# Fourier phase: PE transposes of the position results rebuilt as paired 64-row half transposes over four PSUM banks

A Trainium2 kernel in Tile, reviewed for correctness before it was run.

## The reference

~~~python
import math
import jax, jax.numpy as jnp
from jax import lax
import numpy as np
D_MODEL = 1024
BATCH = 1
SEQ = 2048
DEPTH = 2
DEC_BATCH = 1
DEC_SEQ = 512
PAST_LEN = 128
HEAD_DIM = 64
N_HEADS = D_MODEL // HEAD_DIM
N_KV_HEADS = N_HEADS // 4
GROUP = N_HEADS // N_KV_HEADS
ATTN_WIDTH = N_HEADS * HEAD_DIM
KV_WIDTH = N_KV_HEADS * HEAD_DIM
ATTN_IN_WIDTH = 2 * ATTN_WIDTH + 2 * KV_WIDTH
WINDOW = 128
BLOCK = 128
NUM_BUCKETS = 32
MAX_DISTANCE = 128
N_FGROUPS = 4
FGROUP_CH = D_MODEL // N_FGROUPS
FOURIER_WIDTH = D_MODEL
RMS_EPS = 1e-6
N_MIXERS = 2
N_ATTN_LAYERS = (DEPTH + 1) // 2
N_FOURIER_LAYERS = DEPTH // 2
kernel_name = "hybrid_window_gqa_fnet_encoder"
def rmsnorm(x, g):
    xf = x.astype(jnp.float32)
    inv = lax.rsqrt(jnp.mean(xf * xf, axis=-1, keepdims=True) + RMS_EPS)
    return (xf * inv * g.astype(jnp.float32)).astype(x.dtype)
def t5_bucket_np(rel):
    half = NUM_BUCKETS // 2
    n = -rel
    ret = (n < 0).astype(np.int32) * half
    n = np.abs(n)
    max_exact = half // 2
    is_small = n < max_exact
    large = max_exact + (np.log(np.maximum(n, 1) / max_exact) / math.log(MAX_DISTANCE / max_exact)
                         * (half - max_exact)).astype(np.int32)
    large = np.minimum(large, half - 1)
    return (ret + np.where(is_small, n, large)).astype(np.int32)
def band_windows(t, nb):
    b = t.shape[0]
    tp = jnp.pad(t, ((0, 0), (BLOCK, BLOCK), (0, 0), (0, 0)))
    tb = tp.reshape(b, nb + 2, BLOCK, t.shape[2], t.shape[3])
    return jnp.concatenate([tb[:, :-2], tb[:, 1:-1], tb[:, 2:]], axis=2)
def banded_gqa_with_sink(q, k, v, rel_bias, sink):
    b, s = q.shape[0], q.shape[1]
    nb = s // BLOCK
    qb = q.reshape(b, nb, BLOCK, N_KV_HEADS, GROUP, HEAD_DIM)
    kw = band_windows(k, nb)
    vw = band_windows(v, nb)
    qi = np.arange(BLOCK)[:, None]
    kj = np.arange(3 * BLOCK)[None, :]
    rel = kj - BLOCK - qi
    band = np.abs(rel) <= WINDOW
    kpos = (np.arange(nb)[:, None] - 1) * BLOCK + np.arange(3 * BLOCK)[None, :]
    valid = (kpos >= 0) & (kpos < s)
    mask = jnp.asarray(band[None, :, :] & valid[:, None, :])
    bucket = jnp.asarray(t5_bucket_np(rel))
    bias = rel_bias.astype(jnp.float32)[bucket]
    bias = jnp.transpose(bias, (2, 0, 1)).reshape(N_KV_HEADS, GROUP, BLOCK, 3 * BLOCK)
    scale = HEAD_DIM ** -0.5
    scores = jnp.einsum('bnqhgd,bnkhd->bnhgqk', qb, kw).astype(jnp.float32) * scale + bias
    scores = jnp.where(mask[None, :, None, None, :, :], scores, -jnp.inf)
    sk = sink.astype(jnp.float32).reshape(N_KV_HEADS, GROUP)[None, None, :, :, None, None]
    m = jnp.maximum(jnp.max(scores, axis=-1, keepdims=True), sk)
    p = jnp.exp(scores - m)
    denom = jnp.sum(p, axis=-1, keepdims=True) + jnp.exp(sk - m)
    p = p / denom
    o = jnp.einsum('bnhgqk,bnkhd->bnqhgd', p, vw.astype(jnp.float32))
    return o.reshape(b, s, ATTN_WIDTH).astype(q.dtype)
def attention_layer(x, g, w_in, w_out, sink, rel_bias):
    b, s, _ = x.shape
    h = rmsnorm(x, g)
    z = h @ w_in
    q = z[..., :ATTN_WIDTH].reshape(b, s, N_HEADS, HEAD_DIM)
    k = z[..., ATTN_WIDTH:ATTN_WIDTH + KV_WIDTH].reshape(b, s, N_KV_HEADS, HEAD_DIM)
    v = z[..., ATTN_WIDTH + KV_WIDTH:ATTN_WIDTH + 2 * KV_WIDTH].reshape(b, s, N_KV_HEADS, HEAD_DIM)
    gate = z[..., ATTN_WIDTH + 2 * KV_WIDTH:]
    o = banded_gqa_with_sink(q, k, v, rel_bias, sink)
    return x + (o * jax.nn.silu(gate)) @ w_out
def fourier_layer(x, g, w_gate, w_out):
    b, s, d = x.shape
    h = rmsnorm(x, g)
    hg = h.astype(jnp.float32).reshape(b, s, N_FGROUPS, FGROUP_CH)
    f = jnp.fft.fftn(hg, axes=(1, 3), norm="ortho").real
    f = f.reshape(b, s, d).astype(x.dtype)
    gate = h @ w_gate
    return x + (f * jax.nn.silu(gate)) @ w_out
def trunk(x, rel_bias, attn_norm, attn_w_in, attn_w_out, attn_sink,
          fourier_norm, fourier_w_gate, fourier_w_out, final_norm):
    for i in range(DEPTH):
        j = i // N_MIXERS
        if i % N_MIXERS == 0:
            x = attention_layer(x, attn_norm[j], attn_w_in[j], attn_w_out[j], attn_sink[j], rel_bias)
        else:
            x = fourier_layer(x, fourier_norm[j], fourier_w_gate[j], fourier_w_out[j])
    return rmsnorm(x, final_norm)
def setup_inputs(seed: int = 0) -> dict:
    key = jax.random.key(seed)
    ks = jax.random.split(key, 12)
    f32 = jnp.float32
    return {
        "x_prompt": jax.random.normal(ks[0], (BATCH, SEQ, D_MODEL), f32),
        "x_sample": jax.random.normal(ks[1], (DEC_BATCH, DEC_SEQ, D_MODEL), f32),
        "rel_bias": 0.5 * jax.random.normal(ks[2], (NUM_BUCKETS, N_HEADS), f32),
        "attn_norm": 1.0 + 0.02 * jax.random.normal(ks[3], (N_ATTN_LAYERS, D_MODEL), f32),
        "attn_w_in": jax.random.normal(ks[4], (N_ATTN_LAYERS, D_MODEL, ATTN_IN_WIDTH), f32) * D_MODEL ** -0.5,
        "attn_w_out": jax.random.normal(ks[5], (N_ATTN_LAYERS, ATTN_WIDTH, D_MODEL), f32) * ATTN_WIDTH ** -0.5,
        "attn_sink": 0.5 * jax.random.normal(ks[6], (N_ATTN_LAYERS, N_HEADS), f32),
        "fourier_norm": 1.0 + 0.02 * jax.random.normal(ks[7], (N_FOURIER_LAYERS, D_MODEL), f32),
        "fourier_w_gate": jax.random.normal(ks[8], (N_FOURIER_LAYERS, D_MODEL, FOURIER_WIDTH), f32) * D_MODEL ** -0.5,
        "fourier_w_out": jax.random.normal(ks[9], (N_FOURIER_LAYERS, FOURIER_WIDTH, D_MODEL), f32) * FOURIER_WIDTH ** -0.5,
        "final_norm": 1.0 + 0.02 * jax.random.normal(ks[10], (D_MODEL,), f32),
    }
def reference(x_prompt, x_sample, rel_bias, attn_norm, attn_w_in, attn_w_out, attn_sink,
              fourier_norm, fourier_w_gate, fourier_w_out, final_norm):
    y_prompt = trunk(x_prompt, rel_bias, attn_norm, attn_w_in, attn_w_out, attn_sink,
                     fourier_norm, fourier_w_gate, fourier_w_out, final_norm)
    y_sample = trunk(x_sample, rel_bias, attn_norm, attn_w_in, attn_w_out, attn_sink,
                     fourier_norm, fourier_w_gate, fourier_w_out, final_norm)
    return (y_prompt, y_sample)
_drawn_inputs = setup_inputs
def setup_inputs(seed=0):
    import zlib
    import numpy as np
    out = dict(_drawn_inputs(seed))
    spreads = {}
    factors = {'attn_norm': 8.0, 'attn_sink': 8.0, 'fourier_norm': 36.032, 'final_norm': 8.532}
    for name, (base, spread) in spreads.items():
        noise = np.random.default_rng([zlib.crc32(name.encode()), seed]).standard_normal(out[name].shape)
        drawn = base * np.exp(spread * noise) if base else spread * noise
        out[name] = __import__('jax').numpy.asarray(drawn.astype(out[name].dtype))
    for name, factor in factors.items():
        out[name] = (out[name] * factor).astype(out[name].dtype)
    return out
~~~

## The kernel before

This version passed the check below.

Parts that the change does not touch are left out, as marked.

~~~python
import math
from collections import namedtuple
from contextlib import ExitStack
import concourse.bass as bass
from concourse import mybir
from concourse.masks import make_identity
from concourse._compat import with_exitstack
F32 = mybir.dt.float32
F32R = mybir.dt.float32r
BF16 = mybir.dt.bfloat16
I32 = mybir.dt.int32
AF = mybir.ActivationFunctionType
ALU = mybir.AluOpType
PSUM = bass.MemoryType.PSUM
ISSUE = mybir.DependencyInfo(mybir.DependencyClass.NoSync, mybir.DependencyReason.DATA)
DRAM = bass.MemoryType.DRAM
P = 128
D = 1024
SEQ = 2048
DEC = 512
T = SEQ + DEC
KD = D // P
NH = 16
HD = 64
EPS = 1e-6
WARM = 10
BIG = 2.0 ** 100
LINE = 512
LATE = (8, 9)
AGAIN = (0, 10, 11, 12)
CH = 512
CHUNKS = [(2048, SEQ, T), (0, 0, SEQ), (512, 0, SEQ), (1024, 0, SEQ), (1536, 0, SEQ)]
# ... lines 33 to 37 left out
):
    nc = tc.nc
    PE, ACT, DVE, POOL, SP = nc.tensor, nc.scalar, nc.vector, nc.gpsimd, nc.sync
    cpool = ctx.enter_context(tc.tile_pool(name="cpool", bufs=1))
    main = ctx.enter_context(tc.tile_pool(name="main", bufs=1))
    xp = ctx.enter_context(tc.tile_pool(name="xp", bufs=1))
    wstack = ctx.enter_context(ExitStack())
    wp = wstack.enter_context(tc.tile_pool(name="wp", bufs=1, side="right"))
    dram = ctx.enter_context(tc.tile_pool(name="dram", bufs=1, space=DRAM))
    pstack = ctx.enter_context(ExitStack())
    banks = [pstack.enter_context(tc.tile_pool(name="psum", bufs=4, space=PSUM))]
    ident = cpool.tile([P, P], F32, name="ident")
    make_identity(nc, ident)
    mhalf = cpool.tile([P, 8], F32, name="mhalf")
    POOL.memset(mhalf, -0.5)
    g0s = cpool.tile([P, KD], F32, name="g0s")
    x1d = dram.tile([T, D], F32, name="x1d")
    s2d = [dram.tile([n, D], F32, name=f"s2d{i}") for i, n in enumerate((SEQ, DEC))]
    odd = dram.tile([3, 2, P, D], F32, name="odd")
    gsd = dram.tile([4, P, D], F32, name="gsd")
    wsd = [dram.tile([P, 2, D], F32R, name=f"wsd{i}") for i in range(28)]
    evd = dram.tile([3, 2, P, D], F32, name="evd")
    sumd = [[dram.tile([P, 2, 512], F32, name=f"sumd{r}_{k}") for k in range(4)] for r in range(2)]
    b21d = [dram.tile([P, 2, 512], F32R, name=f"b21d{k}") for k in range(4)]
    fbd = [dram.tile([P, 2, 512], F32R, name=f"fbd{k}") for k in range(KD)]
    ftd = {w: [dram.tile([P, 2, 512], F32R, name=f"f{w}d{k}") for k in range(4)] for w in ("T1", "T2", "T3", "N4")}
    god = {k1: [dram.tile([P, D], F32, name=f"god{k1}_{i}") for i in range(2)] for k1 in (7, 3, 5)}
    def bank(name):
        return banks[-1].tile([P, 512], F32, tag="bank", name=name)
    def xtile(shape, dtype, name):
        return xp.tile(shape, dtype, align_bytes=LINE, tag="x", bufs=4, name=name)
    def htile(shape, dtype, name):
        return main.tile(shape, dtype, align_bytes=LINE, tag="hT", bufs=8, name=name)
    def inv_rms(ss, n, name, place=lambda ins: None):
        inv = main.tile([P, 8], F32, tag="inv", bufs=2, name=name)
        place(DVE.tensor_scalar(inv[:, :n], ss[:, :n], 1.0 / D, EPS, ALU.mult, ALU.add))
        POOL.tensor_tensor(inv[:, :n], inv[:, :n], mhalf[:, :n], ALU.pow)
        return inv
    def matmul3(out, a, b, start, stop, more=False):
        for i, j in ((0, 0), (0, 1), (1, 0)):
            pe(PE.matmul(out, a[i], b[j], start=start and i + j == 0, stop=stop and i == 1, skip_group_check=more))
# ... lines 79 to 85 left out
    def load_w(c, n, name, lo_engine=None, late=None, w32=None):
        w = wp.tile([P, 2, D], F32R, align_bytes=LINE, tag="w", bufs=4, name=f"w{name}")
# ... lines 88 to 110 left out
    def after(ins, anchor):
        if anchor is not None:
            tc.add_manual_dep(ins.ins, anchor.ins.name, ISSUE, reason="issue order")
    def seq(engine, ins):
        after(ins, chain.get(engine))
        chain[engine] = ins
        return ins
    def pe(ins):
        return seq(PE, ins) if PE in chain else ins
    def attention_phase():
        with ExitStack() as es:
            ap = es.enter_context(tc.tile_pool(name="attn", bufs=1))
            spsum = es.enter_context(tc.tile_pool(name="spsum", bufs=1, space=PSUM))
            stage.append(lambda name: wp.tile([P, D], F32, align_bytes=LINE, tag="uT", bufs=8, name=name))
            stage.append(lambda name: xtile([P, D], F32, name))
            def stats(c):
                tok, lo_t, hi_t = CHUNKS[c]
                nt = min(640, hi_t - tok) // P
                ss = main.tile([P, 8], F32, tag="ss", bufs=2, name=f"ss{c}")
# ... lines 130 to 144 left out
            def spread(c, inv, place=None):
                tok, lo_t, hi_t = CHUNKS[c]
                nt = min(640, hi_t - tok) // P
                if c:
                    invb = ap.tile([P, 640], F32, tag="invb", name=f"invb{c}")
                else:
                    invb = main.tile([P, 512], F32, tag="xr", bufs=3, name=f"invb{c}")
# ... lines 152 to 159 left out
            def make_h(c, invb, between={}):
# ... lines 161 to 163 left out
                for k in range(KD):
                    if invb is None:
                        if k % 2 == 0:
                            xk2 = wp.tile([P, 2, CH], F32, align_bytes=LINE, tag="uT", bufs=8, name=f"xk{c}_{k}")
# ... lines 168 to 174 left out
                    h = main.tile([P, 2, CH], F32R, align_bytes=LINE, tag="hT", bufs=8, name=f"h{c}_{k}")
# ... lines 176 to 184 left out
                    if n > CH:
                        if k % 4 == 0:
                            hl = ap.tile([P, 4, 2, P], F32R, align_bytes=LINE, tag="qab", bufs=2, name=f"hl{c}_{k}")
# ... lines 188 to 195 left out
            g0r = ap.tile([KD, P], F32, tag="tmp", bufs=2, name="g0r")
# ... lines 197 to 208 left out
            wk = wp.tile([P, 2, D], F32R, align_bytes=LINE, tag="w", bufs=4, name="wk0_0")
# ... lines 210 to 212 left out
            def piece(i):
                t, c0, c1 = parts[i]
                if wk2[t] is None:
                    wk2[1] = (
                        wp.tile([P, 2, D], F32R, align_bytes=LINE, tag="w", bufs=4, name="wk0_1"),
# ... lines 218 to 231 left out
            def bias_rows():
                rowd = dram.tile([NH, 512], F32, name="rowd")
                rb = ap.tile([33, NH], F32, tag="tmp", bufs=2, name="rb")
                DVE.memset(rb[32:33], 1.0)
                after(SP.dma_start(rb[:32], rel_bias), last_x[0])
                rbs = cpool.tile([33, 2, NH], F32R, name="rbs")
                oh = ap.tile([33, 512], F32, tag="s", bufs=2, name="oh")
                after(SP.dma_start(oh, onehot), last_x[0])
                ohr = ap.tile([33, 512], F32R, tag="tmp", bufs=2, name="ohr")
# ... lines 241 to 246 left out
                brow = ap.tile([NH, 512], F32, tag="tmp", bufs=2, name="brow")
                DVE.tensor_copy(brow, bp[:NH])
                POOL.dma_start(rowd, brow)
                sk = ap.tile([P, NH], F32, tag="sk", name="sk")
# ... lines 251 to 254 left out
            for i in range(4):
                spt.append(spsum.tile([P, 512], F32, name=f"spt{i}"))
# ... lines 257 to 259 left out
            kall = ap.tile([P, 4, 2, 768], F32R, align_bytes=LINE, name="kwin")
# ... lines 261 to 267 left out
            def kv_proj(c, hs, halo, norms=None, early=None):
# ... lines 269 to 285 left out
                wk = early or [load_w(c, 8 + t, f"k{c}_{t}", DVE) for t in range(2)]
                def wslice(w, k, c0, n):
                    hi, lo = w[k // 4]
                    ks = slice((k % 4) * 256 + c0, (k % 4) * 256 + c0 + n)
                    return hi[:, ks], lo[:, ks]
                def cols(h, c0, n):
                    return h[0][:, c0 : c0 + n], h[1][:, c0 : c0 + n]
                kps = [spt[1 + t][:, :n] for t in range(2)]
# ... lines 294 to 296 left out
                if halo:
# ... lines 298 to 300 left out
                    kh = ap.tile([P, 256], F32, tag="tmp", bufs=2, name=f"kh{c}")
# ... lines 302 to 318 left out
                for i0 in range(0, len(blocks), 4):
# ... lines 320 to 328 left out
                    for i, (src, c0, b) in enumerate(group):
                        v = ap.tile([P, 4, 2, HD], F32R, align_bytes=LINE, tag="v", bufs=6, name=f"v{c}_{b}")
                        vp = ps[i].rearrange("p (g d) -> p g d", g=4)
                        sc = 0.5
                        if inv is not None:
                            sc = ap.tile([P, 1], F32, tag="vsc", bufs=2, name=f"vsc{c}_{b}")
# ... lines 335 to 349 left out
            def qg_proj(c, p, hs, res, invb=None):
# ... lines 351 to 364 left out
                def evac_q():
                    ps = scaled(st["psq"], invb, f"q{p}")
                    qab = ap.tile([P, 2, CH], F32R, align_bytes=LINE, tag="qab", bufs=2, name=f"qab{c}_{p}")
# ... lines 368 to 371 left out
                def evac_g():
                    ps = scaled(st["psg"], invb, f"g{p}")
                    th = ap.tile([P, CH], F32, tag="tmp", bufs=2, name=f"th{c}_{p}")
                    seq(ACT, ACT.activation(th, ps, AF.Tanh, scale=0.5))
                    s = ap.tile([P, CH], F32, tag="s", bufs=2, name=f"s{c}_{p}")
# ... lines 377 to 388 left out
            def attention(c, p, res, uTs):
# ... lines 390 to 392 left out
                def start(behind=None):
                    bt = ap.tile([P, 2, 386], F32, tag="bias", bufs=2, name=f"b{c}_{p}")
# ... lines 395 to 400 left out
                    uT = wp.tile([P, 2, CH], F32R, align_bytes=LINE, tag="uT", bufs=8, name=f"uT{c}_{p}")
# ... lines 402 to 433 left out
                def biased(b, j):
                    e0, e1 = edges(b)
                    ps = st.pop(("ps", b, j))
                    s = st[b, j] = ap.tile([P, 388], F32, tag="S", bufs=5, name=f"S{c}_{p}_{b}_{j}")
# ... lines 438 to 458 left out
                def transp(b, second):
                    gb, k0, k1 = span(b)
                    ss = [st.pop((b, j)) for j in range(2)]
                    if not second:
                        st["pts"] = ap.tile([P, 2, 2, 3, 2, P], F32R, align_bytes=LINE, tag="pt", bufs=1, name=f"pts{c}_{p}_{b}")
# ... lines 464 to 498 left out
                def out_evac(b):
                    ps = st.pop("av").rearrange("p (b h q) -> p b h q", b=2, h=2)
                    t2 = ap.tile([64, 2, 2, P], F32, tag="t2", bufs=1, name=f"t2{c}_{p}_{b}")
# ... lines 502 to 506 left out
                    else:
                        o, eng = ap.tile([P, 2, P], F32, tag="o", bufs=2, name=f"o{c}_{p}_{b}"), POOL
# ... lines 509 to 524 left out
            def out_proj(c, uTs):
# ... lines 526 to 542 left out
                def residual(half, i, place=None):
                    if place is None:
                        place = main.tile([P, 512], F32, tag="xr", bufs=3, name=f"xr{c}_{half}_{i}")
# ... lines 546 to 550 left out
                def places():
                    t = ap.tile([P, 6, 512], F32, align_bytes=LINE, tag="pt", bufs=1, name=f"xrl{c}")
# ... lines 553 to 603 left out
            def out_sums(k):
                rows = []
                def load():
                    for r in (k, k + 4):
# ... lines 608 to 610 left out
                        rows.append(t)
                def sums(two):
                    (b11, b12), (b21, b22) = ((t[:, 0], t[:, 1]) for t in rows)
                    if two:
# ... lines 615 to 634 left out
            AT = (1, 4, 6, 9, 13, 17, 18, 20, 23, 26, 27, 32, 33)
            EXTRA = {c: dict(zip(AT, gate_sums(c - 1) + out_sums(c - 1))) for c in range(1, 5)}
# ... lines 637 to 642 left out
            def ahead():
                def transform():
                    t = ready["table"] = ap.tile([P, 640], F32, tag="invb", name="chan32")[:, :512]
# ... lines 646 to 670 left out
            AHEAD = ahead()
# ... lines 672 to 677 left out
            for c in range(len(CHUNKS)):
# ... lines 679 to 729 left out
                for n in range(17):
# ... lines 731 to 750 left out
                    if old:
                        old[0].transp(older[0], 0)
                    if new:
                        for j in range(2):
                            new[0].biased(one, j)
                        new[0].scores(two, spt[2:])
                    if old:
                        old[0].transp(older[1], 1)
                    if n == 15:
                        for j in range(2):
                            new[0].biased(two, j)
                    if old:
                        for b in older:
                            old[0].parts(b)
                    if new:
                        for j in range(2):
                            new[0].exps(one, j)
                    if split and c:
                        split()
                        split = None
                    if new:
                        if n < 15:
                            for j in range(2):
                                new[0].biased(two, j)
                        while late:
                            late.pop()()
                        new[0].divide(one, 0, False)
                        for j in range(2):
                            new[0].exps(two, j)
                        new[0].divide(one, 1, on_act == one)
                        for j in range(2):
                            new[0].divide(two, j, j and on_act == two)
                    for i in range(quota[2 * n] if n < 15 else 18 - n):
                        (work or op).pop(0)()
# ... lines 785 to 797 left out
                    for i in range(half):
                        (work or op).pop(0)()
                chain.pop(PE)
                if c == len(CHUNKS) - 1:
                    for i in range(2):
# ... lines 803 to 806 left out
    def fourier_phase(tail):
        with ExitStack() as es:
            fp = es.enter_context(tc.tile_pool(name="four", bufs=1, reuse_waits="tile"))
            psum2 = es.enter_context(tc.tile_pool(name="psum2", bufs=3, space=PSUM, side="right", reuse_waits="tile"))
            gb = fp.tile([P, D], F32, tag="gb", bufs=1, name="g1b")
            mir = fp.tile([P, 8], I32, name="mir")
            def left(shape, dtype, name):
                return fp.tile(shape, dtype, align_bytes=LINE, tag="L", bufs=20, name=name)
            def right(shape, dtype, name):
                return zp.tile(shape, dtype, align_bytes=LINE, tag="R", bufs=16, name=name)
            ch = ready["chan"]
            def zt(name):
                return right([P, D], F32, name)
            def split(t, src, lo_engine=DVE):
                ACT.copy(t[:, 0], src)
                for cs in (slice(0, 256), slice(256, 512)) if lo_engine is POOL else (slice(0, 512),):
                    lo_engine.tensor_tensor(t[:, 1, cs], src[:, cs], f32(t[:, 0, cs]), ALU.subtract)
                return t[:, 0], t[:, 1]
            def split_T(src, name, flip=False):
                out = []
                for hf in range(2):
                    ps = bank(f"tr{name}_{hf}")
                    for k in range(4):
                        c0 = (hf * 4 + k) * P
                        PE.transpose(ps[:, k * P : (k + 1) * P], src[:, c0 : c0 + P], ident)
                    t = main.tile([P, 2, 512], F32R, align_bytes=LINE, tag="hT", bufs=8, name=f"tT{name}_{hf}")
                    src4 = ps.rearrange("p (k q) -> p k q", k=4)
                    if flip:
                        src4 = src4[:, :, ::-1]
                    hi, lo = (t[:, i].rearrange("p (k q) -> p k q", k=4) for i in range(2))
                    ACT.copy(hi, src4)
                    DVE.tensor_tensor(lo, src4, f32(hi), ALU.subtract)
                    for k in range(4):
                        out.append((t[:, 0, k * P : (k + 1) * P], t[:, 1, k * P : (k + 1) * P]))
                return out
            def sumsq(src, name, place=lambda ins: None):
                ss = main.tile([P, 8], F32, tag="ss", bufs=2, name=f"ss{name}")
                junk = fp.tile([P, 512], F32, tag="c12", bufs=1, name=f"jk{name}").bitcast(BF16)
                ACT.activation(junk, src, AF.Square, accum_out=ss[:, 0:1])
                return inv_rms(ss, 1, f"inv{name}", place)
            class Pair:
# ... lines 848 to 854 left out
                def norms(self, i):
                    xt = self.x[i]
                    inv = sumsq(xt, f"b{self.ts[i]}")
                    after(DVE.scalar_tensor_tensor(xt, xt, inv[:, 0:1], gb, ALU.mult, ALU.mult), last_z[0])
                def turn(self, i, hf):
                    name = f"b{self.ts[i]}_{hf}"
                    ps = bank(f"tr{name}")
                    for k in range(4):
                        c0 = (k * 2 + hf) * P
                        PE.transpose(ps[:, k * P : (k + 1) * P], self.x[i][:, c0 : c0 + P], ident)
                    self.ps[i, hf] = ps
                    if (i, hf) != (1, 0):
                        self.A[i, hf] = self.own(ps, name)
                def own(self, src, name):
                    t = htile([P, 2, 512], F32R, f"tT{name}")
                    ACT.copy(t[:, 0], src)
                    DVE.tensor_tensor(t[:, 1], src, f32(t[:, 0]), ALU.subtract)
                    return t[:, 0], t[:, 1]
                def odd(self):
# ... lines 874 to 876 left out
                def sums(self, i):
                    ps, F = self.ps, self.F
                    if i in (1, 4):
                        self.pair = xtile([P, 2, 512], F32, f"s{i}_{self.n}")
                    out = F[i] = self.pair[:, i in (2, 3)]
                    if i % 2:
                        ACT.copy(out, ps[1, 0])
# ... lines 884 to 892 left out
                def z(self, hf):
                    t = self.ts[0]
                    if hf == 0:
                        self.zs[0] = zt(f"z{t}")
                    ps = bank(f"z{t}_{hf}")
                    for gg in range(2):
                        gs = slice((hf * 2 + gg) * P, (hf * 2 + gg + 1) * P)
                        for kk in range(2):
                            a = self.A[0, kk]
# ... lines 902 to 909 left out
                def z_odd_even(self):
                    t = self.ts[1]
                    self.zs[1] = zt(f"z{t}")
                    for g in range(4):
                        ps = bank(f"z{t}_{g}")
                        for odd, m in enumerate((self.S[1], self.diff)):
                            to = ps[:, odd * 256 : odd * 256 + 256].rearrange("p (a n) -> p a n", a=2)
                            for part in range(2):
# ... lines 918 to 926 left out
            last_z, last_c = [None], [None]
            def prod(out, a, b, ks, first):
                for k in ks:
                    cs = slice(k * P, (k + 1) * P)
# ... lines 931 to 938 left out
            def gates(pr, hooks):
                n, A, S = pr.n, pr.A, pr.S
                W = psum2.tile([P, 512], F32, tag="acc", name=f"W{n}")
                Z = psum2.tile([P, 512], F32, tag="acc", name=f"Z{n}")
                X = psum2.tile([P, 512], F32, tag="acc", name=f"X{n}")
# ... lines 944 to 946 left out
                def silu(c, i, half):
                    th = main.tile([P, 512], F32, tag="xr", bufs=3, name=f"gt{pr.ts[i]}_{half}")
# ... lines 949 to 970 left out
                c12 = fp.tile([P, 512], F32, tag="c12", bufs=1, name=f"c12_{n}")
# ... lines 972 to 1037 left out
            banks.append(es.enter_context(tc.tile_pool(name="psum3", bufs=5, space=PSUM, reuse_waits="tile")))
            zp = es.enter_context(tc.tile_pool(name="zp", bufs=1, side="right", reuse_waits="tile"))
# ... lines 1040 to 1095 left out
            gfb = fp.tile([P, D], F32, tag="gb", bufs=1, name="gfb")
# ... lines 1097 to 1114 left out
            def halves_of(name, gr, gs, hf):
                out = []
                for i, g in enumerate((gr, gs)):
                    if g is not None:
                        t = main.tile([P, 2, 512], F32R, align_bytes=LINE, tag="hT", bufs=8, name=f"g{name}_{hf}_{i}")
# ... lines 1120 to 1125 left out
            def position(name, tab, gr, gs, tiles, loads=None, parts=None, between=None, later=None):
                s2s, tb = loads or position_loads(name, tab, tiles)
                cs, sn, ns = [(tb[:, 2 * i], tb[:, 2 * i + 1]) for i in range(3)]
                bp = bank(f"B{name}")
                us = [zt(f"u{name}_{i}") for i in range(len(tiles))]
                for hf in range(2):
                    if hf and between:
                        between()
                    ts = parts[hf] if parts and parts[hf] else halves_of(name, gr, gs, hf)
                    def acc(out, tabs, c0, n):
                        for i, (w, t) in enumerate(zip(tabs, ts)):
                            v = [
                                t[:, part].rearrange("p (g c) -> p g c", g=2)[:, :, c0 : c0 + n]
                                for part in range(2)
                            ]
                            matmul3(out, w, v, i == 0, i == len(ts) - 1)
                    a = bank(f"A{name}_{hf}")[:, :260].rearrange("p (g c) -> p g c", g=2)
                    acc(a, (cs, ns), 0, 130)
                    b = bp[:, hf * 256 : hf * 256 + 256].rearrange("p (g c) -> p g c", g=2)
                    acc(b, (sn, cs), P, P)
                    uv = [u.rearrange("p (g c) -> p g c", g=4)[:, 2 * hf : 2 * hf + 2] for u in us]
                    ACT.copy(uv[0][:, :, 0 : P + 1], a[:, :, 0 : P + 1])
                    re, im = uv[0][:, :, 1:P], b[:, :, 1:P]
# ... lines 1149 to 1153 left out
                    last_b[0] = DVE.tensor_tensor(re, re, im, ALU.subtract)
                for u, s2 in zip(us, s2s):
                    if later is None:
                        DVE.tensor_tensor(u, u, s2, ALU.mult)
                    else:
                        later.append(lambda u=u, s2=s2: after(DVE.tensor_tensor(u, u, s2, ALU.mult), last_c[0]))
                return list(zip(us, tiles))
            def out_rows(r):
                dst, off = (y_prompt, 0) if r[0] < SEQ else (y_sample, SEQ)
# ... lines 1163 to 1171 left out
            def finish(uT, r):
                r0 = r[0]
                x2 = residual(r)
                for half in range(2):
                    ps = psum2.tile([P, 512], F32, tag="acc", name=f"fo{r0}_{half}")
# ... lines 1177 to 1180 left out
                normed(x2, r)
            class Outs:
                def __init__(self, k1, us):
                    self.n, self.us, self.ps, self.A, self.F, self.S, self.x2 = k1, us, {}, {}, {}, {}, None
                def load(self):
                    self.x2 = [residual(r) for u, r in self.us]
                def turn(self, i, hf):
                    u, r = self.us[i]
                    ps = bank(f"tr{self.n}_{i}{hf}")
                    for k in range(4):
                        c0 = (hf * 4 + k) * P
                        PE.transpose(ps[:, k * P : (k + 1) * P], u[:, c0 : c0 + P], ident)
                    v = ps.rearrange("p (k q) -> p k q", k=4)
                    self.ps[i, hf] = v[:, :, ::-1] if r[2] is not None else v
                def own(self, i, hf):
                    t = htile([P, 2, 512], F32R, f"tT{self.n}_{i}{hf}")
                    hi, lo = (t[:, j].rearrange("p (k q) -> p k q", k=4) for j in range(2))
                    ACT.copy(hi, self.ps[i, hf])
                    DVE.tensor_tensor(lo, self.ps[i, hf], f32(hi), ALU.subtract)
                    self.A[i, hf] = t[:, 0], t[:, 1]
                def sums(self, i):
                    ps, F = self.ps, self.F
                    if i in (1, 4):
                        self.pair = left([P, 2, 512], F32, f"F{i}_{self.n}")
                    out = F[i] = self.pair[:, i in (2, 3)].rearrange("p (k q) -> p k q", k=4)
                    if i % 2:
                        ACT.copy(out, ps[1, 0])
# ... lines 1208 to 1211 left out
                        4: lambda: (ps[0, 1], F[2], ALU.subtract),
                    }[i]()
                    DVE.tensor_tensor(out, a, b, op)
                    t = (right if i < 3 else htile)([P, 2, 512], F32R, f"S{i}_{self.n}")
                    self.S[i] = split(t, self.pair[:, i in (2, 3)])
                def operands(self):
                    self.turn(0, 0)
                    self.own(0, 0)
                    self.turn(1, 0)
                    self.turn(1, 1)
                    self.sums(1)
                    self.sums(2)
                    self.turn(0, 1)
                    self.sums(4)
                    self.own(0, 1)
                    self.sums(3)
                    self.own(1, 1)
                def products(self, hooks, last=False):
                    A, S, four = self.A, self.S, range(4)
                    (xa, xb), q = self.x2, (slice(0, 512), slice(512, 1024))
                    W = psum2.tile([P, 512], F32, tag="acc", name=f"Wo{self.n}")
                    Z = psum2.tile([P, 512], F32, tag="acc", name=f"Zo{self.n}")
                    def add(t, half, ps):
                        DVE.tensor_tensor(t[:, q[half]], t[:, q[half]], ps, ALU.add)
                    prod(W, A[0, 0], wo[0:4], four, True)
                    add(xa, 0, W)
                    hooks[0]()
                    prod(Z, S[1], ft["T1"], four, True)
                    add(xb, 1, Z)
                    def third():
                        prod(W, S[2], ft["T2"], four, False)
                        add(xa, 1, W)
                    hooks[1](third)
                    prod(Z, S[4], wo[12:16], four, False)
                    add(xa, 1, Z)
                    X = psum2.tile([P, 512], F32, tag="acc", name=f"Xo{self.n}")
                    prod(X, A[0, 1], wo[4:8], four, True)
                    add(xa, 0, X)
                    hooks[2]()
                    if not last:
                        normed(xa, self.us[0][1])
                    else:
                        ya, yb = zt("ya"), zt("yb")
                        turned = DVE.tensor_tensor(ya, xa, gfb, ALU.mult)
                        inv = sumsq(xa, "fa", lambda ins: after(ins, turned))
                        scaled = ACT.activation(ya, ya, AF.Copy, scale=inv[:, 0:1])
                        SP.dma_start(out_rows(self.us[0][1]), ya)
                    prod(W, S[3], ft["T3"], four, False)
                    add(xb, 1, W)
                    if not last:
                        prod(W, A[1, 1], ft["N4"], four, False)
                        add(xb, 0, W)
                        normed(xb, self.us[1][1])
                        return
                    ss = main.tile([P, 8], F32, tag="ss", bufs=2, name="ssl")
                    junk = fp.tile([P, 512], F32, tag="c12", bufs=1, name="jkl").bitcast(BF16)
                    def square(cs, i):
                        return ACT.activation(junk[:, cs], xb[:, cs], AF.Square, accum_out=ss[:, i : i + 1])
                    def weigh(cs, prev):
                        ins = DVE.tensor_tensor(yb[:, cs], xb[:, cs], gfb[:, cs], ALU.mult)
                        after(ins, prev)
                        return ins
                    after(square(q[1], 0), scaled)
                    add(xb, 0, W)
                    prev = None
                    for half in range(2):
                        cs = slice(half * 256, half * 256 + 256)
                        V = bank(f"Vo{half}")[:, :256]
                        prod(V, A[1, 1], [(w[0][:, cs], w[1][:, cs]) for w in ft["N4"]], four, True)
                        prev = DVE.tensor_tensor(xb[:, cs], xb[:, cs], V, ALU.add)
                        square(cs, 1 + half)
                        if not half:
                            prev = weigh(q[1], prev)
                            sums = DVE.tensor_scalar(ss[:, 0:1], ss[:, 0:1], 1.0 / D, EPS, ALU.mult, ALU.add)
                            after(sums, prev)
                        else:
                            after(prev, sums)
                    mean = DVE.scalar_tensor_tensor(ss[:, 1:2], ss[:, 1:2], 1.0 / D, ss[:, 0:1], ALU.mult, ALU.add)
                    after(mean, prev)
                    weigh(slice(0, 256), mean)
                    inv = main.tile([P, 8], F32, tag="inv", bufs=2, name="invl")
                    DVE.scalar_tensor_tensor(inv[:, 0:1], ss[:, 2:3], 1.0 / D, ss[:, 1:2], ALU.mult, ALU.add)
                    POOL.tensor_tensor(inv[:, 0:1], inv[:, 0:1], mhalf[:, 0:1], ALU.pow)
                    out = out_rows(self.us[1][1])
                    for i, on_act in ((0, False), (3, True), (2, False), (1, False)):
                        cs = slice(i * 256, i * 256 + 256)
                        if on_act:
                            ACT.activation(yb[:, cs], yb[:, cs], AF.Copy, scale=inv[:, 0:1])
# ... lines 1300 to 1305 left out
            def f_sums(w, place):
                for k in range(4):
                    t = place([P, 2, 512], F32R, f"f{w}_{k}")
                    SP.dma_start(f32(t), f32(ftd[w][k]))
                    ft[w].append((t[:, 0], t[:, 1]))
            def pair(k1, R, base):
                if k1 == 0 or 2 * k1 == R:
                    return [(base + k1, R, None)]
                return [(base + k1, R, None), (base + R - k1, R, k1 if R == 16 else 0)]
            pend = []
            def step(*positions):
                new = [t for p in positions for t in position(*p)]
                if pend:
                    finish(*pend.pop(0))
                new = [(split_T(u, f"u{r[0]}", r[2] is not None), r) for u, r in new]
                for f in pend:
                    finish(*f)
                pend[:] = new
            def sample(k1, ids, g_place, s2_places, tb_place):
                name, tiles = f"s{k1}", pair(k1, 4, SEQ)
                gl = []
                for i, place in zip(ids, g_place):
# ... lines 1328 to 1333 left out
            POOL.dma_start(mir, mirror)
            first, early, wo, w32f, products = [], [], [], [], []
            def f_load(k):
                if k < 4:
# ... lines 1338 to 1345 left out
            def f_split(k):
                for kk in range(2):
                    t = left([P, 2, 512], F32R, f"wo{2 * k + kk}")
                    src = w32f[k][:, kk]
                    tc.keep_in_program_order(ACT.copy(t[:, 0], src))
                    DVE.tensor_tensor(t[:, 1], src, f32(t[:, 0]), ALU.subtract)
                    wo.append((t[:, 0], t[:, 1]))
            def turn_first(i):
                u, r = first[i]
                pend.append((split_T(u, f"u{r[0]}", r[2] is not None), r))
            one = sample(1, (2, 3), (xtile, xtile), (xtile, left), htile)
            gates(pairs[-1], {
                0: [lambda: f_load(0)],
                1: [lambda: f_load(1), lambda: early.append(sample(0, (0,), (left,), (xtile,), left))],
                2: [lambda: f_load(2), lambda: early.append(sample(2, (1,), (left,), (xtile,), left))],
                3: [lambda: first.extend(position(*one, later=products)), lambda: f_load(3)],
                4: [lambda: [f() for f in products], lambda: f_load(4)],
                5: [lambda: turn_first(0), lambda: f_load(5)],
                6: [lambda: turn_first(1)],
            })
            new = position(*early[0])
            f_split(4)
            new += position(*early[1])
            f_split(5)
            for k in (6, 7):
                f_load(k)
            for k in (6, 7):
                f_split(k)
            finish(*pend.pop(0))
            new = [(split_T(u, f"u{r[0]}", r[2] is not None), r) for u, r in new]
            finish(*pend.pop(0))
            pend += new
            G = {}
            w0, w2 = [], []
            for i, l in enumerate((w0, w2)):
                for a in range(3):
                    t = zt(f"ev{a}_{i}")
# ... lines 1383 to 1385 left out
            A, S = ALU.add, ALU.subtract
# ... lines 1387 to 1391 left out
            def emit(*ks):
                step(*((f"p{k1}", k1, *G[k1], pair(k1, 16, 0)) for k1 in ks))
            e, g4r = pm(w0[0], w0[2], "e0")
            f, g4s = pm(w0[1], w0[3], "f0")
# ... lines 1396 to 1409 left out
            for a in range(4):
                for i, l in enumerate((pc, qs)):
                    if a == 3:
                        l.append(kept[2 + i])
# ... lines 1414 to 1439 left out
            for k1 in (7, 3, 5):
                for t, g in zip(god[k1], G[k1]):
                    ACT.dma_start(t, g)
            o = Outs(6, position("p6", 6, *G[6], pair(6, 16, 0), None, p6))
            f_sums("T1", right)
            f_sums("T2", right)
            finish(*pend.pop(0))
            o.operands()
            finish(*pend.pop(0))
            o.load()
            def reads(k1):
# ... lines 1451 to 1457 left out
            for k1, k2 in ((1, 7), (7, 3), (3, 5), (5, None)):
# ... lines 1459 to 1465 left out
                def transform(third):
                    if not ft["N4"]:
                        f_sums("N4", left)
                    nxt["o"] = Outs(k1, position(name, k1, *gl, tiles, (nxt["s"], tb), nxt["p"], third))
                def turns():
                    nxt["o"].operands()
                    nxt["o"].load()
# ... lines 1473 to 1509 left out
def layout(x_prompt, x_sample, rel_bias, attn_norm, attn_w_in, attn_w_out, attn_sink,
# ... lines 1511 to 1519 left out
    w_in = np.concatenate([cols(w[:, :1024]), wide(w[:, 1024:1280]), wide(w[:, 1280:1536]), cols(w[:, 1536:])], axis=0)
    def halves(a):
        return a.reshape(4, 2, P, 2, 512).transpose(3, 0, 2, 1, 4).reshape(2, 4, P, D)
    j = np.arange(256)
# ... lines 1524 to 1530 left out
_OUTS = [((SEQ, D), 'float32'), ((DEC, D), 'float32')]
def kernel(**inputs):
# ... lines 1533 to 1539 left out
    for name, a in layout(**{k: _np.asarray(v) for k, v in inputs.items()}).items():
        a = _np.ascontiguousarray(a)
        arrays[f"in_{name}_dram"] = a
        args.append(nc.dram_tensor(f"in_{name}_dram", a.shape, _mybir.dt.from_np(a.dtype), kind="ExternalInput").ap())
    for i, (shape, dtype) in enumerate(_OUTS):
        dt = _mybir.dt.from_np(_np.dtype(dtype))
        args.append(nc.dram_tensor(f"out_{i}_dram", shape, dt, kind="ExternalOutput").ap())
# ... lines 1547 to 1552 left out
~~~

## The change

The position results `u` must be transposed before the output projection, and until now that took full 128-row transposes, one bank after another. The new `half_turns` splits each 128×128 block into two transposes of 64 partitions. It issues them alternately on the lower and upper halves of the PE array, so that neighbouring instructions can run side by side into different banks. `turned_two` and `Outs.turns` supply four banks at a time, and `turned` keeps the full-width path for the two tiles that are turned one by one.

~~~diff
--- before.py
+++ after.py
@@ -821,15 +821,27 @@
                 ACT.copy(t[:, 0], src)
                 for cs in (slice(0, 256), slice(256, 512)) if lo_engine is POOL else (slice(0, 512),):
                     lo_engine.tensor_tensor(t[:, 1, cs], src[:, cs], f32(t[:, 0, cs]), ALU.subtract)
                 return t[:, 0], t[:, 1]
-            def split_T(src, name, flip=False):
-                out = []
+            def half_turns(four):
+                prev = None
+                for pair in ((0, 1), (2, 3), (1, 0), (3, 2)):
+                    for k in range(4):
+                        for h, (ps, src, hf) in enumerate(four[i] for i in pair):
+                            hp, c0, q0 = slice(64 * h, 64 * h + 64), (hf * 4 + k) * P, k * P + 64 * h
+                            ins = PE.transpose(ps[:, q0 : q0 + 64], src[hp, c0 : c0 + P], ident[hp, hp])
+                            after(ins, prev)
+                            prev = ins
+            def turned(u, r, halves=None):
+                name, flip, out = f"u{r[0]}", r[2] is not None, []
                 for hf in range(2):
-                    ps = bank(f"tr{name}_{hf}")
-                    for k in range(4):
-                        c0 = (hf * 4 + k) * P
-                        PE.transpose(ps[:, k * P : (k + 1) * P], src[:, c0 : c0 + P], ident)
+                    if halves:
+                        ps = halves[hf]
+                    else:
+                        ps = bank(f"tr{name}_{hf}")
+                        for k in range(4):
+                            c0 = (hf * 4 + k) * P
+                            PE.transpose(ps[:, k * P : (k + 1) * P], u[:, c0 : c0 + P], ident)
                     t = main.tile([P, 2, 512], F32R, align_bytes=LINE, tag="hT", bufs=8, name=f"tT{name}_{hf}")
                     src4 = ps.rearrange("p (k q) -> p k q", k=4)
                     if flip:
                         src4 = src4[:, :, ::-1]
@@ -837,9 +849,13 @@
                     ACT.copy(hi, src4)
                     DVE.tensor_tensor(lo, src4, f32(hi), ALU.subtract)
                     for k in range(4):
                         out.append((t[:, 0, k * P : (k + 1) * P], t[:, 1, k * P : (k + 1) * P]))
-                return out
+                return out, r
+            def turned_two(two):
+                four = [(bank(f"tru{r[0]}_{hf}"), u, hf) for u, r in two for hf in range(2)]
+                half_turns(four)
+                return [turned(u, r, [f[0] for f in four[2 * i : 2 * i + 2]]) for i, (u, r) in enumerate(two)]
             def sumsq(src, name, place=lambda ins: None):
                 ss = main.tile([P, 8], F32, tag="ss", bufs=2, name=f"ss{name}")
                 junk = fp.tile([P, 512], F32, tag="c12", bufs=1, name=f"jk{name}").bitcast(BF16)
                 ACT.activation(junk, src, AF.Square, accum_out=ss[:, 0:1])
@@ -1183,16 +1199,17 @@
                 def __init__(self, k1, us):
                     self.n, self.us, self.ps, self.A, self.F, self.S, self.x2 = k1, us, {}, {}, {}, {}, None
                 def load(self):
                     self.x2 = [residual(r) for u, r in self.us]
-                def turn(self, i, hf):
-                    u, r = self.us[i]
-                    ps = bank(f"tr{self.n}_{i}{hf}")
-                    for k in range(4):
-                        c0 = (hf * 4 + k) * P
-                        PE.transpose(ps[:, k * P : (k + 1) * P], u[:, c0 : c0 + P], ident)
-                    v = ps.rearrange("p (k q) -> p k q", k=4)
-                    self.ps[i, hf] = v[:, :, ::-1] if r[2] is not None else v
+                def turns(self):
+                    four = []
+                    for i, hf in ((0, 0), (1, 0), (1, 1), (0, 1)):
+                        u, r = self.us[i]
+                        ps = bank(f"tr{self.n}_{i}{hf}")
+                        four.append((ps, u, hf))
+                        v = ps.rearrange("p (k q) -> p k q", k=4)
+                        self.ps[i, hf] = v[:, :, ::-1] if r[2] is not None else v
+                    half_turns(four)
                 def own(self, i, hf):
                     t = htile([P, 2, 512], F32R, f"tT{self.n}_{i}{hf}")
                     hi, lo = (t[:, j].rearrange("p (k q) -> p k q", k=4) for j in range(2))
                     ACT.copy(hi, self.ps[i, hf])
@@ -1214,15 +1231,12 @@
                     DVE.tensor_tensor(out, a, b, op)
                     t = (right if i < 3 else htile)([P, 2, 512], F32R, f"S{i}_{self.n}")
                     self.S[i] = split(t, self.pair[:, i in (2, 3)])
                 def operands(self):
-                    self.turn(0, 0)
+                    self.turns()
                     self.own(0, 0)
-                    self.turn(1, 0)
-                    self.turn(1, 1)
                     self.sums(1)
                     self.sums(2)
-                    self.turn(0, 1)
                     self.sums(4)
                     self.own(0, 1)
                     self.sums(3)
                     self.own(1, 1)
@@ -1316,9 +1330,9 @@
             def step(*positions):
                 new = [t for p in positions for t in position(*p)]
                 if pend:
                     finish(*pend.pop(0))
-                new = [(split_T(u, f"u{r[0]}", r[2] is not None), r) for u, r in new]
+                new = turned_two(new)
                 for f in pend:
                     finish(*f)
                 pend[:] = new
             def sample(k1, ids, g_place, s2_places, tb_place):
@@ -1350,10 +1364,9 @@
                     tc.keep_in_program_order(ACT.copy(t[:, 0], src))
                     DVE.tensor_tensor(t[:, 1], src, f32(t[:, 0]), ALU.subtract)
                     wo.append((t[:, 0], t[:, 1]))
             def turn_first(i):
-                u, r = first[i]
-                pend.append((split_T(u, f"u{r[0]}", r[2] is not None), r))
+                pend.append(turned(*first[i]))
             one = sample(1, (2, 3), (xtile, xtile), (xtile, left), htile)
             gates(pairs[-1], {
                 0: [lambda: f_load(0)],
                 1: [lambda: f_load(1), lambda: early.append(sample(0, (0,), (left,), (xtile,), left))],
@@ -1371,9 +1384,9 @@
                 f_load(k)
             for k in (6, 7):
                 f_split(k)
             finish(*pend.pop(0))
-            new = [(split_T(u, f"u{r[0]}", r[2] is not None), r) for u, r in new]
+            new = turned_two(new)
             finish(*pend.pop(0))
             pend += new
             G = {}
             w0, w2 = [], []
~~~

## The check

The check is the build for the chip, then a run in the instruction-level simulator with its race detector on. The run must end, and the outputs must be finite and agree with the reference within bounds. The ways it can end:

A. it passes
B. a data race: two accesses to the same memory (SBUF, PSUM or DRAM) that nothing orders, a PSUM bank conflict among them
C. a semaphore race: a wait that different increments can meet, or an increment or clear that is not ordered with a wait and can change what the wait sees
D. deadlock or hang: instructions wait on each other for ever, whether the build finds the cycle, the simulator stops, or the run times out
E. NaN or inf turns up in an output or on the way
F. wrong values: finite, but they differ from the reference by more than the check allows
G. a read of memory that was never written or still holds another tile's data, or an access out of bounds
H. the build refuses the kernel: no space, an operand or instruction that the hardware rules do not allow, or a check of the builder such as low-precision accumulation
I. the chip stops the program with an error

## The review, before the run

**PSUM writes from two row halves (least trust).** The Trainium skill's PSUM page says that two row tiles must not write the same bank × quadrant at the same time, and that software has to see to it. The order is `((0, 1), (2, 3), (1, 0), (3, 2))`, with `h` alternating inside each `k`.
- Number the 32 transposes 0 to 31. Bank 0 takes its lower-half writes at 0, 2, 4, 6 and its upper-half writes at 17, 19, 21, 23.
- Bank 1 takes upper at 1, 3, 5, 7 and lower at 16, 18, 20, 22. Banks 2 and 3 repeat this at 8–15 and 24–31.
- The closest change of half in one bank is therefore 7 to 16, nine issues apart. Between them, each half has worked four times on the other two banks.
- `after(ins, prev)` fixes this order, so the scheduler cannot bring the two passes together. The TensorE page has matmuls start and end in program order. At its floor of about 25 ns per issue, nine issues are about 225 ns, against about 190 ns for one warm N=64 matmul.
- A detector that demanded a semaphore here regardless of time would object. Nothing shown says it does.

**Geometry.** `src[hp, c0 : c0 + P]` is [64, 128] and `ident[hp, hp]` is a diagonal 64×64 block, hence an identity. The output `ps[:, q0 : q0 + 64]` is [128, 64] with `q0 = k * P + 64 * h`. So out[c, q] = src[64h+q, c0+c]. The eight pieces of a bank tile all 512 columns exactly once. Operands start at partition 0 or 64, which are legal row positions. Everything is F32, so the values match the old path.

**Written bits.** Eight closed transposes per bank replace four. Nothing accumulates there, and clearing the bits leaves data alone, so earlier columns survive as they did before.

**Readers.** `ACT.copy(hi, src4)`, `own` and `sums` read the whole bank, so the tracked dependency covers both halves. Bank 0 is complete at 23 and bank 1 at 22. The remaining writes go to banks 2 and 3, so there is no PE-against-reader collision.

**Bank slots.** `psum3` has `bufs=5` and four are open at once. First writes fall at 0, 1, 8, 9, the same order as the `bank()` calls in both callers. Earlier holders include `bp` and the two `A` banks of each `position`. They are evacuated into `u` tiles, without needing anything from the turns. `Outs.operands` already held all four banks alive until `sums` and `own`; making the last one earlier needs no fifth bank.

**hT slots (8).** In `step`, the second pending result holds two and `turned_two` adds four, making six. In the `Outs` loop, `S[3]` and `A[1, 1]` may hold two while the next operands add five, making seven. The order of `htile` first writes in `operands` is unchanged.

**R slots.** The turns of the first `u` now also wait for the second. Both are written by `position` before either was turned in the old code, so no cycle appears.

**Counts.** `half_turns` needs exactly two results. `sample(0)` and `sample(2)` give one each. A `pair` with R = 16 and k1 between 1 and 7 gives two. Positions 0 and 8 give one each and must be emitted together. Those calls are hidden, but the `emit(*ks)` signature fits this.

**Names and returns.** `turned` returns `(out, r)`, which matches `finish(*pend.pop(0))`. The local `turned` in `products` and the loop variable `pair` shadow only inside their own functions. `after` accepts `None`. `PE.transpose` must return an instruction handle, as the other engine calls passed to `after` do.

**Uninitialised reads, semaphores.** `u` is read over the same bytes as before, and `ident` over no others. There is no hand-written semaphore.

Chances: A 83%, B 6%, C 1%, D 3%, E 0.5%, F 2%, G 0.5%, H 3%, I 1%.
Forecast: A.

## The result

The version failed with a data race.

~~~text
PsumBankConflict: PSUM bank conflict (core 0): PE WRITE(tru2048_1_15557) and the earlier PE WRITE(tru2048_1_15557) both use PSUM bank 1, partitions 0-31, and nothing orders them: the earlier instruction is PE instruction #8555 and engine PE is only synchronized with PE instructions through #8544. PSUM collision: two Tensor Engine matmuls from different row tiles (stationary operands at SBUF partitions 64 and 0, tiling mode 64x128) write the same PSUM bank quadrant (partitions 0-127 and 0-127) without ordering. The PE array runs different row tiles of one tiling mode concurrently; on trn2 this is NRT error 1004 (PSUM_COLLISION) at 4 or more fp32 columns per matmul and silently wrong sums at 1-2 columns. Order the two with a semaphore wait, or put them on different banks. (neuron-cc's scheduler fences such pairs, in a pass concourse does not run; Tile serializes the accesses to each PSUM bank.)
Prior Instruction I-15567 :  PE Matmult out=[dt.float32@tru2048_1_15557_set+448:[[512, 128], [1, 64]]] in=[dt.float32@ident_72_set+8256:[[128, 64], [1, 64]], dt.float32@us0_0_15409_set+66432:[[1024, 64], [1, 128]]] start_tensor_calc=True stop_tensor_calc=True is_transpose=True tile_size=(64, 128) tile_position=(64, 0) 
Current Instruction I-15576 :  PE Matmult out=[dt.float32@tru2048_1_15557_set:[[512, 128], [1, 64]]] in=[dt.float32@ident_72_set:[[128, 64], [1, 64]], dt.float32@us0_0_15409_set+512:[[1024, 64], [1, 128]]] start_tensor_calc=True stop_tensor_calc=True is_transpose=True tile_size=(64, 128) tile_position=(0, 0) 
~~~

## Why

**The fault.** `half_turns` puts transposes from two row tiles of the PE array into one PSUM bank and orders them only by issue. The lines are `for pair in ((0, 1), (2, 3), (1, 0), (3, 2)):`, the operands `src[hp, c0 : c0 + P], ident[hp, hp]`, and `after(ins, prev)`.

`hp` is partitions 0–63 for `h` = 0 and 64–127 for `h` = 1. The message shows this as `tile_position=(0, 0)` and `tile_position=(64, 0)` with `tile_size=(64, 128)`. Each bank is visited with one `h` in the first two pairs and the other `h` in the last two.

**How the message arises.** Number the 32 transposes of one call from 0.
- `tru2048_1` is the bank with `hf` = 1 of the first result, so it is `four[1]`. The source `us0_0` is the tile of `sample(0, ...)`, so this is the `turned_two(new)` call after `f_split`, not one in `step`.
- Prior instruction: pair (0, 1), k = 3, `h` = 1, which is number 7. Its output column is `q0` = 3·128 + 64 = 448, as in `set+448`. Its source offset is 64·1024 + (4+3)·128 = 66432, as printed.
- Current instruction: pair (1, 0), k = 0, `h` = 0, which is number 16. Its output column is 0 and its source offset is (4+0)·128 = 512, as printed.

Their ids, I-15567 and I-15576, are nine apart, as 7 and 16 are. Number 16 is the first transpose to put a second row half into a bank already used by the other, so this bank is reported first.

`after` adds an edge of the class `ISSUE`, built with `mybir.DependencyClass.NoSync`. That fixes the issue order and gives no wait for completion. The tool finds PE synchronized with its own instructions only through #8544, before #8555. The two writes touch disjoint columns, but the rule is by bank and quadrant, so that does not help. The same pattern stands in banks 0, 2 and 3 and in the calls from `step` and `Outs.turns`.

**Repair.** None is shown. The smallest that the evidence supports (not run) is full-height transposes inside `half_turns`:

~~~python
            def half_turns(four):
                prev = None
                for ps, src, hf in four:
                    for k in range(4):
                        c0 = (hf * 4 + k) * P
                        ins = PE.transpose(ps[:, k * P : (k + 1) * P], src[:, c0 : c0 + P], ident)
                        after(ins, prev)
                        prev = ins
~~~

Every write then comes from the same full-height tile, as in the version that passed. This removes the cause, and also the intended overlap.

At least two repairs would keep the halves. One is a real semaphore wait: 16 on the completion of 7, and 24 on that of 15. The other is a layout in which each bank receives only one half, with readers changed to match. Neither was run.

`turned`, which turns full-height tiles, the new return value `(out, r)` and the changed order in `operands` do not cause this report.

**Not settled.** The message says that Tile serializes the accesses to each PSUM bank, yet no wait stands between these two. Why none was emitted is not shown. Nor is it shown whether anything else would fail once this is mended.

## On a chip

It can do harm: the PSUM page of the Trainium skill reports that colliding writes from different row tiles of one tiling mode into one bank and quadrant raise error 1004 at four or more fp32 columns, and these write 64. Whether numbers 7 and 16, nine issues apart, really overlap on silicon was not measured here, and by the tool's message nothing makes 16 wait for 7 to finish.

## The review in hindsight

The review named the right place, counted the closest pair as "7 to 16, nine issues apart", and even wrote that "A detector that demanded a semaphore here regardless of time would object." It then gave B 6% and forecast A.

The step that went wrong is "At its floor of about 25 ns per issue, nine issues are about 225 ns, against about 190 ns for one warm N=64 matmul." It put a time estimate where the rule it had just cited asks for synchronisation by software.

The estimate was also unsound. The 25 ns is a floor for successive matmuls. Matmuls on distinct row groups are documented to start about 4 ns apart, which is the overlap this change seeks. With alternating halves the lower half reaches number 16 four of its own issues after number 8, so 225 ns is not a safe minimum. The latency formula used is given for bf16 at full array depth, while these are fp32 transposes of 64 rows. In-order start and end do not exclude overlap either.

The line that gives the warning before any run is `ISSUE = mybir.DependencyInfo(mybir.DependencyClass.NoSync, mybir.DependencyReason.DATA)`. "`after(ins, prev)` fixes this order" is true of issue only.

## What to carry to other kernels

When a change splits PE work into row tiles, list for each PSUM bank and quadrant the start partitions of the SBUF operands of every matmul that writes it. If two of one tiling mode differ, look for a wait on completion or an explicit drain between them: disjoint columns, program order and a NoSync edge are not enough. Do not replace that wait by a count of nanoseconds, since row tiles exist to run at the same time. The tool's message also offers different banks for the two row tiles; a bank that the other row tile uses later needs the same check.
